# Start-up phase reworked: gain vector loading, tensor-engine warm-up matmuls, and the order of the first normalisation, transposes and weight splits

A Trainium2 kernel in Tile, reviewed for correctness before it was run.

## The reference

~~~python
import jax, jax.numpy as jnp
from jax import lax
import numpy as np
D_MODEL = 1024
BATCH = 1
SEQ = 256
DEPTH = 2
GRID_W = 64
PLE_DIM = 256
EPS = 1e-6
GLA_HEADS = 4
GLA_DK = 128
GLA_DV = 256
GLA_KEY = GLA_HEADS * GLA_DK
GLA_VAL = GLA_HEADS * GLA_DV
GLA_RANK = 16
GLA_TAU = 16.0
GLA_CHUNK = 64
ATTN_HEADS = 8
ATTN_KV_HEADS = 2
HEAD_DIM = 128
ATTN_Q = ATTN_HEADS * HEAD_DIM
ATTN_KV = ATTN_KV_HEADS * HEAD_DIM
Q_BLOCK = 128
ROPE_THETA = 10000.0
ROPE_AXIS_DIM = HEAD_DIM // 2
FFN_HIDDEN = -(-8 * D_MODEL // (3 * 256)) * 256
IN_SPLITS = (GLA_KEY, GLA_KEY, GLA_VAL, GLA_VAL, GLA_RANK, GLA_RANK,
             ATTN_Q, ATTN_KV, ATTN_KV, D_MODEL, D_MODEL)
IN_WIDTH = sum(IN_SPLITS)
kernel_name = "hybrid_gla_axialrope_gqa_encoder"
def rms_norm(x, g):
    xf = x.astype(jnp.float32)
    y = xf * lax.rsqrt(jnp.mean(xf * xf, axis=-1, keepdims=True) + EPS)
    return (y * g.astype(jnp.float32)).astype(x.dtype)
def axial_rope_tables(seq_len):
    rows = seq_len // GRID_W
    row = jnp.repeat(jnp.arange(rows, dtype=jnp.float32), GRID_W)
    col = jnp.tile(jnp.arange(GRID_W, dtype=jnp.float32), rows)
    inv = ROPE_THETA ** (-jnp.arange(0, ROPE_AXIS_DIM, 2, dtype=jnp.float32) / ROPE_AXIS_DIM)
    ang = jnp.stack([row[:, None] * inv, col[:, None] * inv], axis=1)
    return jnp.cos(ang), jnp.sin(ang)
def apply_axial_rope(x, cos, sin):
    b, s, h, d = x.shape
    xr = x.astype(jnp.float32).reshape(b, s, h, 2, 2, d // 4)
    c = cos[None, :, None]
    sn = sin[None, :, None]
    x1, x2 = xr[..., 0, :], xr[..., 1, :]
    out = jnp.stack([x1 * c - x2 * sn, x2 * c + x1 * sn], axis=-2)
    return out.reshape(b, s, h, d).astype(x.dtype)
def gla_chunked(q, k, v, log_a):
    b, s, h, dk = q.shape
    dv = v.shape[-1]
    n = s // GLA_CHUNK
    c = GLA_CHUNK
    def chunks(t):
        return t.reshape(b, n, c, h, t.shape[-1]).transpose(1, 0, 3, 2, 4)
    q, k, v, la = chunks(q), chunks(k), chunks(v), chunks(log_a)
    cum = jnp.cumsum(la, axis=3)
    last = cum[:, :, :, -1:, :]
    q_dec = q * jnp.exp(cum)
    k_intra = k * jnp.exp(-cum)
    k_state = k * jnp.exp(last - cum)
    mask = jnp.tril(jnp.ones((c, c), dtype=bool))
    scores = jnp.where(mask, jnp.einsum('nbhid,nbhjd->nbhij', q_dec, k_intra), 0.0)
    o_intra = jnp.einsum('nbhij,nbhjv->nbhiv', scores, v)
    def step(state, xs):
        qd, ks, vc, lst = xs
        o = jnp.einsum('bhid,bhdv->bhiv', qd, state)
        state = state * jnp.exp(lst[:, :, 0, :])[..., None] + jnp.einsum('bhjd,bhjv->bhdv', ks, vc)
        return state, o
    s0 = jnp.zeros((b, h, dk, dv), jnp.float32)
    _, o_inter = lax.scan(step, s0, (q_dec, k_state, v, last))
    o = o_intra + o_inter
    return o.transpose(1, 0, 3, 2, 4).reshape(b, s, h, dv)
def gqa_attention(q, k, v):
    b, s, hq, hd = q.shape
    hkv = k.shape[2]
    g = hq // hkv
    nb = s // Q_BLOCK
    qb = q.reshape(b, nb, Q_BLOCK, hkv, g, hd).transpose(1, 0, 2, 3, 4, 5)
    scale = hd ** -0.5
    def block(qblk):
        sc = jnp.einsum('bqkgd,bskd->bkgqs', qblk, k).astype(jnp.float32) * scale
        pr = jax.nn.softmax(sc, axis=-1).astype(v.dtype)
        return jnp.einsum('bkgqs,bskd->bqkgd', pr, v)
    out = lax.map(block, qb)
    return out.transpose(1, 0, 2, 3, 4, 5).reshape(b, s, hq * hd)
def hybrid_layer(h, p_i, cos, sin, g_mix_pre, w_in, w_alpha_up, b_alpha, g_gla_out,
                 g_q_norm, g_k_norm, w_o_gla, w_o_attn, w_out, g_mix_post,
                 g_ffn_pre, w_ffn_in, w_ffn_out, g_ffn_post, w_ple_proj, w_ple_gate, g_ple_post):
    b, s, _ = h.shape
    f32 = jnp.float32
    u = rms_norm(h, g_mix_pre)
    offsets = np.cumsum(IN_SPLITS)[:-1].tolist()
    (gq, gk, gv, gg, ra_f, ra_b, aq, ak, av, gate_a, gate_b) = jnp.split(u @ w_in, offsets, axis=-1)
    qh = gq.astype(f32).reshape(b, s, GLA_HEADS, GLA_DK) * (GLA_DK ** -0.5)
    kh = gk.astype(f32).reshape(b, s, GLA_HEADS, GLA_DK)
    vh = gv.astype(f32).reshape(b, s, GLA_HEADS, GLA_DV)
    la_f = (jax.nn.log_sigmoid(ra_f.astype(f32) @ w_alpha_up[0].astype(f32) + b_alpha[0].astype(f32))
            / GLA_TAU).reshape(b, s, GLA_HEADS, GLA_DK)
    la_b = (jax.nn.log_sigmoid(ra_b.astype(f32) @ w_alpha_up[1].astype(f32) + b_alpha[1].astype(f32))
            / GLA_TAU).reshape(b, s, GLA_HEADS, GLA_DK)
    o_f = gla_chunked(qh, kh, vh, la_f)
    o_b = gla_chunked(qh[:, ::-1], kh[:, ::-1], vh[:, ::-1], la_b[:, ::-1])[:, ::-1]
    o_gla = rms_norm(o_f + o_b, g_gla_out).reshape(b, s, GLA_VAL).astype(h.dtype)
    branch_a = (o_gla * jax.nn.silu(gg)) @ w_o_gla
    q = apply_axial_rope(rms_norm(aq.reshape(b, s, ATTN_HEADS, HEAD_DIM), g_q_norm), cos, sin)
    k = apply_axial_rope(rms_norm(ak.reshape(b, s, ATTN_KV_HEADS, HEAD_DIM), g_k_norm), cos, sin)
    v = av.reshape(b, s, ATTN_KV_HEADS, HEAD_DIM)
    branch_b = gqa_attention(q, k, v) @ w_o_attn
    mixed = jax.nn.sigmoid(gate_a) * branch_a + jax.nn.sigmoid(gate_b) * branch_b
    h = h + rms_norm(mixed @ w_out, g_mix_post)
    gate, up = jnp.split(rms_norm(h, g_ffn_pre) @ w_ffn_in, 2, axis=-1)
    h = h + rms_norm((jax.nn.silu(gate) * up) @ w_ffn_out, g_ffn_post)
    e = p_i @ w_ple_proj
    h = h + rms_norm(jax.nn.sigmoid(h @ w_ple_gate) * e, g_ple_post)
    return h
def setup_inputs(seed: int = 0) -> dict:
    key = jax.random.key(seed)
    ks = jax.random.split(key, 24)
    f32 = jnp.float32
    def w(k, shape, fan_in):
        return jax.random.normal(k, shape, f32) * (fan_in ** -0.5)
    def gain(k, shape):
        return 1.0 + 0.05 * jax.random.normal(k, shape, f32)
    return {
        "x": jax.random.normal(ks[0], (BATCH, SEQ, D_MODEL), f32),
        "p": jax.random.normal(ks[1], (DEPTH, BATCH, SEQ, PLE_DIM), f32),
        "g_mix_pre": gain(ks[2], (DEPTH, D_MODEL)),
        "w_in": w(ks[3], (DEPTH, D_MODEL, IN_WIDTH), D_MODEL),
        "w_alpha_up": w(ks[4], (DEPTH, 2, GLA_RANK, GLA_KEY), GLA_RANK),
        "b_alpha": 1.0 + 0.1 * jax.random.normal(ks[5], (DEPTH, 2, GLA_KEY), f32),
        "g_gla_out": gain(ks[6], (DEPTH, GLA_DV)),
        "g_q_norm": gain(ks[7], (DEPTH, HEAD_DIM)),
        "g_k_norm": gain(ks[8], (DEPTH, HEAD_DIM)),
        "w_o_gla": w(ks[9], (DEPTH, GLA_VAL, D_MODEL), GLA_VAL),
        "w_o_attn": w(ks[10], (DEPTH, ATTN_Q, D_MODEL), ATTN_Q),
        "w_out": w(ks[11], (DEPTH, D_MODEL, D_MODEL), D_MODEL),
        "g_mix_post": gain(ks[12], (DEPTH, D_MODEL)),
        "g_ffn_pre": gain(ks[13], (DEPTH, D_MODEL)),
        "w_ffn_in": w(ks[14], (DEPTH, D_MODEL, 2 * FFN_HIDDEN), D_MODEL),
        "w_ffn_out": w(ks[15], (DEPTH, FFN_HIDDEN, D_MODEL), FFN_HIDDEN),
        "g_ffn_post": gain(ks[16], (DEPTH, D_MODEL)),
        "w_ple_proj": w(ks[17], (DEPTH, PLE_DIM, D_MODEL), PLE_DIM),
        "w_ple_gate": w(ks[18], (DEPTH, D_MODEL, D_MODEL), D_MODEL),
        "g_ple_post": gain(ks[19], (DEPTH, D_MODEL)),
    }
def reference(x, p, g_mix_pre, w_in, w_alpha_up, b_alpha, g_gla_out, g_q_norm, g_k_norm,
              w_o_gla, w_o_attn, w_out, g_mix_post, g_ffn_pre, w_ffn_in, w_ffn_out,
              g_ffn_post, w_ple_proj, w_ple_gate, g_ple_post):
    cos, sin = axial_rope_tables(x.shape[1])
    h = x
    for i in range(DEPTH):
        h = hybrid_layer(h, p[i], cos, sin, g_mix_pre[i], w_in[i], w_alpha_up[i], b_alpha[i],
                         g_gla_out[i], g_q_norm[i], g_k_norm[i], w_o_gla[i], w_o_attn[i],
                         w_out[i], g_mix_post[i], g_ffn_pre[i], w_ffn_in[i], w_ffn_out[i],
                         g_ffn_post[i], w_ple_proj[i], w_ple_gate[i], g_ple_post[i])
    return h
_drawn_inputs = setup_inputs
def setup_inputs(seed=0):
    import zlib
    import numpy as np
    out = dict(_drawn_inputs(seed))
    spreads = {}
    factors = {'g_q_norm': 6.007, 'g_k_norm': 6.474}
    for name, (base, spread) in spreads.items():
        noise = np.random.default_rng([zlib.crc32(name.encode()), seed]).standard_normal(out[name].shape)
        drawn = base * np.exp(spread * noise) if base else spread * noise
        out[name] = __import__('jax').numpy.asarray(drawn.astype(out[name].dtype))
    for name, factor in factors.items():
        out[name] = (out[name] * factor).astype(out[name].dtype)
    return out
~~~

## The kernel before

This version passed the check below.

Parts that the change does not touch are left out, as marked.

~~~python
import math
from contextlib import ExitStack, nullcontext
from itertools import chain
import concourse.bass as bass
import concourse.tile as tile
from concourse import mybir
from concourse._compat import with_exitstack
from concourse.masks import make_identity
F32 = mybir.dt.float32
F32R = mybir.dt.float32r
BF16 = mybir.dt.bfloat16
AF = mybir.ActivationFunctionType
ALU = mybir.AluOpType
AX = mybir.AxisListType
P = 128
T = 256
D = 1024
DEPTH = 2
EPS = 1e-6
SCRATCH = 1024
AHEAD, EMPTY, EMPTY_FIRST = 400, 100, 1600
WAIT, WAIT_FIRST, WAIT_NEXT, WAIT_H, WAIT_FFN, WAIT_MIX = 6, 4, 9, 5, 4, 3
W = dict(r=5, z=6, s0=4, s=3, s1=9, o0=1, o=1, k=4, q=3, a0=1, a1=4, a2=4, a3=1, g=6)
STEPS_FIRST = "00 10 01 11 02 12 03 13".split()
STEPS = "00 01 02 10 03 11 12 13".split()
HIDDEN = 2816
NBLK = HIDDEN // 256
FFN = "uu12u34u5u67" "uo12o34o5o67" "poo12o345o67"
PLAIN, PAIRS = (4, 5, 10), (2, 6, 8)
OUT = (0, 1, 2, 3, 4, 5, 10, 6, 7, 8, 9)
WAIT_PAIR, WAIT_LAST = 9, (3, 4)
UNIT = 2112
RQ = ((0, 288), (288, 672), (672, 1056))
C_GQ, C_GK, C_GV, C_GG, C_RA = 0, 512, 1024, 2048, 3072
C_AQ, C_AK, C_GA, C_GB = 3104, 4128, 4640, 5664
@with_exitstack
def trunk_kernel(ctx: ExitStack, tc: tile.TileContext, a: dict, out: bass.AP):
    nc = tc.nc
    PSUM = bass.MemoryType.PSUM
    cp = ctx.enter_context(tc.tile_pool(name="cp", bufs=1))
    rawp = ctx.enter_context(tc.tile_pool(name="rawp", bufs=2))
    wp = ctx.enter_context(tc.tile_pool(name="wp", bufs=4))
    bigp = ctx.enter_context(tc.tile_pool(name="bigp", bufs=9))
    b4p = ctx.enter_context(tc.tile_pool(name="b4p", bufs=10))
    smp = ctx.enter_context(tc.tile_pool(name="smp", bufs=4))
    accp = ctx.enter_context(tc.tile_pool(name="accp", bufs=8, space=PSUM))
    uid = [0]
    part = ["start"]
    def nm(s):
        uid[0] += 1
        return f"{s}_{part[0]}_{uid[0]}"
    def big(dt=F32):
        return bigp.tile([P, 2048], dt, tag="big", name=nm("big"))
    def mid(dt=F32):
        return b4p.tile([P, 1024], dt, tag="mid", name=nm("mid"))
    def acc():
        return accp.tile([P, 512], F32, tag="acc", name=nm("acc"))
    def aux():
        return accp.tile([P, 512], F32, tag="acc", name=nm("aux"))
    def t512():
        return smp.tile([P, 512], F32, tag="t512", name=nm("t512"), bufs=5)
    def small(n, tag, bufs=None):
        return smp.tile([P, n], F32, tag=tag, name=nm(tag), **({"bufs": bufs} if bufs else {}))
    def mm(o, lhsT, rhs, start, stop):
        return nc.tensor.matmul(o, lhsT, rhs, start=start, stop=stop)
    def mm3(o, l, r, start, stop):
        (lh, ll), (rh, rl) = l, r
        mm(o, lh, rh, start, False)
        mm(o, lh, rl, False, False)
        mm(o, ll, rh, False, stop)
    def vmul(out, in0, in1):
        nc.vector.tensor_tensor(out=out, in0=in0, in1=in1, op=ALU.mult)
    def vsub(out, in0, in1):
        nc.vector.tensor_tensor(out=out, in0=in0, in1=in1, op=ALU.subtract)
    def split(hi, lo, src):
        nc.scalar.copy(hi, src)
        vsub(lo, src, hi.bitcast(F32))
    h = cp.tile([P, 2, D], F32, tag="h", name="h")
    line = {}
    def on(e, f, *args, **kw):
        with tc.issue_after(line[e].ins) if e in line else nullcontext():
            line[e] = f(*args, **kw)
    grow = mid()[0:1, :]
    on("dma", nc.sync.dma_start, grow, a["g_mix_pre"][0].unsqueeze(0))
    def load_x(hf):
        for j in range(2):
            c = slice(j * 512, (j + 1) * 512)
            on("dma", nc.sync.dma_start, h[:, hf, c], a["x"][0, hf * P : (hf + 1) * P, c])
    ident = cp.tile([P, P], F32, tag="ident", name="ident")
    make_identity(nc, ident)
    neghalf = cp.tile([P, 8], F32, tag="neghalf", name="neghalf")
    nc.gpsimd.memset(neghalf, -0.5)
    def unit(w, kh, c0):
        return lambda t: [
            (
                t[:, :2048].rearrange("p (k c) -> p k c", c=512),
                w[kh * 512 : (kh + 1) * 512, c0 : c0 + 512].rearrange("(k p) c -> p k c", p=P),
            )
        ]
    def unit_gate_up(w, kh, b):
        return lambda t: [
            (
                t[:, :2048].rearrange("p (k c) -> p k c", c=512)[:, :, s * 256 : (s + 1) * 256],
                w[kh * 512 : (kh + 1) * 512, s * HIDDEN + b * 256 : s * HIDDEN + (b + 1) * 256].rearrange(
                    "(k p) c -> p k c", p=P
                ),
            )
            for s in range(2)
        ]
    def unit_rows(w, n, c0=0, c1=D, parts=1):
        if parts == 2:
            return lambda t: [
                (t[:, k * (c1 - c0) : (k + 1) * (c1 - c0)], w[(2 * n + k) * P : (2 * n + k + 1) * P, c0:c1])
                for k in range(2)
            ]
        return lambda t: [
            (
                t[:, : 2 * (c1 - c0)].rearrange("p (k c) -> p k c", k=2),
                w[n * 256 : (n + 1) * 256, c0:c1].rearrange("(k p) c -> p k c", p=P),
            )
        ]
    plan = []
    for l in range(DEPTH):
        w = a["w_in"][l]
        plan += [unit_rows(w, n, C_RA, C_RA + 1056, 2 if l + n == 0 else 1) for n in range(4)]
        for c0 in (C_AK, C_GQ, C_GK, C_GV, C_GV + 512, C_GG, C_GG + 512, C_GA, C_GA + 512, C_GB, C_GB + 512):
            plan += [unit(w, kh, c0) for kh in range(2)]
        for j in range(2):
            for wo in (a["w_o_gla"][l], a["w_o_attn"][l]):
# ... lines 130 to 137 left out
        for x in FFN.replace("p", ""):
            if x == "1":
                pair = pairs.pop(0)
            plan.append(plains.pop(0) if x == "u" else outs.pop(0) if x == "o" else (pair, int(x)))
        plan += outs
        plan += [unit_rows(a["w_ple_proj"][l], 0)]
        plan += [unit(a["w_ple_gate"][l], kh, j * 512) for kh in range(2) for j in range(2)]
    class Load:
        def __init__(self, make, own=None, waits=False):
            self.make, self.own, self.waits, self.raw, self.n = make, own, waits, None, 0
        def start(self):
            if self.own:
                self.raw = self.own()
            else:
                self.raw = rawp.tile([P, UNIT], F32, tag="raw", name=nm("raw"))
            return self.make(self.raw)
    class Stream:
        def __init__(self, depth):
# ... lines 156 to 158 left out
            for item in plan:
                if callable(item):
                    x = Load(item)
                    self.loads.append(x)
                    self.jobs.append(lambda x=x: self.plain(x))
                else:
                    units, n = item
                    if n == 1:
                        b11, b12, b21, b22 = units
                        x, z = (Load(b, lambda tag=tag: self.lent(tag), tag == "wh") for b, tag in ((b11, "wh"), (b12, "wl")))
                        y, q = Load(b22, big), Load(b21)
                        pairs[id(units)] = x, y, z, q
                        self.loads += [x, y, z]
                    if n == 5:
                        self.loads.append(q)
                    self.jobs.append(lambda p=pairs[id(units)], n=n: self.step(n, *p))
        def lent(self, tag):
            if tag == "wh":
                self.held += 1
                self.lend = False
            return wp.tile([P, UNIT], F32R, tag=tag, name=nm("lent")).bitcast(F32)
        def load(self, between=lambda: None):
            self.room += 1
            self.start(between)
        def start(self, between=lambda: None):
            while self.loads and (self.lend or not self.loads[0].waits) and (self.loads[0].own or self.room):
                x = self.loads.pop(0)
                self.room -= not x.own
                moves = x.start()
                for dst, src in moves:
                    if self.open:
                        nc.sync.dma_start(dst, src)
                    else:
                        on("dma", nc.sync.dma_start, dst, src)
                    between()
                x.n = sum(math.prod(dst.shape[1:]) for dst, _ in moves)
        def put(self, x, parts=2):
            wh = wp.tile([P, UNIT], F32R, tag="wh", name=nm("wh"))
            wl = wp.tile([P, UNIT], F32R, tag="wl", name=nm("wl"))
            self.ready.append((wh, wl))
            self.held += 1
            cuts = [slice(j * x.n // parts, (j + 1) * x.n // parts) for j in range(parts)]
            return [(wh[:, c], wl[:, c], x.raw[:, c]) for c in cuts]
        def pieces(self):
            return self.jobs.pop(0)()
        def plain(self, x):
            return self.put(x)
# ... lines 206 to 208 left out
        def step(self, n, x, y, z, q):
            c = slice(0, 2048)
            if n == 1:
                self.made(x)
                nc.vector.tensor_tensor(out=x.raw[:, c], in0=x.raw[:, c], in1=z.raw[:, c], op=ALU.add)
            elif n == 2:
                self.made(y)
                nc.vector.tensor_tensor(out=z.raw[:, c], in0=z.raw[:, c], in1=y.raw[:, c], op=ALU.add)
            elif n == 3:
                self.made(x)
                nc.vector.tensor_tensor(out=x.raw[:, c], in0=x.raw[:, c], in1=y.raw[:, c], op=ALU.add)
            elif n == 4:
                self.made(z)
            elif n == 5:
                self.made(x)
                nc.vector.tensor_tensor(out=x.raw[:, c], in0=x.raw[:, c], in1=q.raw[:, c], op=ALU.add)
            elif n == 6:
                self.made(q)
            else:
                self.load()
                self.made(x)
                self.held -= 1
                self.lend = True
        def fill(self):
            while self.open and self.held < self.depth and self.jobs:
                pieces = self.jobs.pop(0)()
                for piece in pieces or ():
                    split(*piece)
                if pieces:
                    self.load()
        def take(self):
            self.fill()
            return self.ready.pop(0)
        def done(self, n=1):
            self.held -= n
# ... lines 244 to 246 left out
    def gain(v, t, n):
        nc.sync.dma_start(t[:, :n], v.unsqueeze(0).broadcast_to([P, n]))
        return t[:, :n]
    class Task:
# ... lines 251 to 254 left out
        def go(self):
# ... lines 256 to 258 left out
            if self.left is None:
                self.over = True
                tasks.remove(self)
        def need(self):
# ... lines 263 to 270 left out
    class Split:
        def __init__(self):
            self.t = {}
            self.makers = {0: [], 1: []}
        def at(self, k, n, t0, tn):
            if k // 4 not in self.t:
                self.t[k // 4] = big(F32R).rearrange("p (k s t) -> p k s t", s=2, t=T)
# ... lines 278 to 309 left out
    def row_rstd(parts, behind=None):
        ss, junk = small(3, "ss"), t512()
        for j, src in enumerate(parts):
            n = src.shape[-1]
            if j == 2 and behind is not None:
                last_square[0] = nc.vector.scalar_tensor_tensor(
                    out=junk[:, :n], in0=src, scalar=1.0 / 1024.0, in1=src, op0=ALU.mult, op1=ALU.mult,
                    accum_out=ss[:, j : j + 1],
                )
            else:
                with tc.issue_after(behind.ins) if j and behind is not None else nullcontext():
                    last_square[0] = nc.scalar.activation(
                        junk[:, :n], src, AF.Square, scale=1.0 / 32.0, accum_out=ss[:, j : j + 1]
                    )
        r = small(1, "rstd")
        with in_turn():
            if len(parts) == 3:
                nc.gpsimd.tensor_tensor(out=ss[:, 0:1], in0=ss[:, 0:1], in1=ss[:, 1:2], op=ALU.add)
            nc.gpsimd.tensor_scalar(
                out=r, in0=ss[:, 0:1], scalar1=ss[:, len(parts) - 1 : len(parts)], scalar2=EPS,
                op0=ALU.add, op1=ALU.add,
            )
        last_pow[0] = nc.gpsimd.tensor_tensor(out=r, in0=r, in1=neghalf[:, 0:1], op=ALU.pow)
        return r
    def scale_gain(out, in0, r, g):
        nc.vector.scalar_tensor_tensor(out=out, in0=in0, scalar=r, in1=g, op0=ALU.mult, op1=ALU.mult)
    def halves(t):
        return [t[:, j * 512 : (j + 1) * 512] for j in range(2)]
    def turn_in(sp, x, hf, wait, plain=None):
        def turn():
            yield wait
            for j, y in enumerate(halves(x)):
                transpose_in(sp, y, 4 * j, 4, hf, plain and plain[j])
        sp.makers[hf].append(Task(turn(), part[0]))
    def pre_norm(g, hf, sp, wait=WAIT, plain=None):
        x, gs = halves(h[:, hf, :]), halves(g)
        with tc.high_priority(AHEAD):
            xn = mid()
            r = row_rstd(x)
            for j, y in enumerate(halves(xn)):
                scale_gain(y, x[j], r, gs[j])
        turn_in(sp, xn, hf, wait, plain)
    def post_norm_add(parts, g, hf, behind=None, store=None):
        with tc.high_priority(AHEAD):
            yt = mid()
            r = row_rstd(parts, behind)
            cuts, c = [], 0
            for src in parts:
                cuts.append(slice(c, c + src.shape[-1]))
                c += src.shape[-1]
            for j, (src, c) in enumerate(zip(parts, cuts)):
                with tc.issue_after(last_square[0].ins) if j and len(parts) == 3 and behind is not None else nullcontext():
                    vmul(yt[:, c], src, g[:, c])
            for c in cuts if store else (slice(0, 512), slice(512, 1024)):
                x = h[:, hf, c]
                nc.vector.scalar_tensor_tensor(out=x, in0=yt[:, c], scalar=r, in1=x, op0=ALU.mult, op1=ALU.add)
                if store:
                    store(c)
    def amode(o, sp, hf, k0, w, first, last, c0=0):
        wh, wl = (t[:, :2048].rearrange("p (k c) -> p k c", c=512)[:, :, c0 : c0 + o.shape[-1]] for t in w)
        sp.need(hf, k0)
        for k in range(4):
            mm3(o, sp.tok(k0 + k, hf), (wh[:, k, :], wl[:, k, :]), first and k == 0, last and k == 3)
            if k % 2 and (k == 3 or o.shape[-1] == 512):
                tick()
    def wmode(os_, sp, k0, w, first, last):
        wh, wl = (t[:, :2048].rearrange("p (k c) -> p k c", c=512) for t in w)
        for hf in range(2):
            sp.need(hf, k0)
        for f in range(4):
            o = os_[f // 2][:, (f % 2) * T : (f % 2 + 1) * T]
            s = slice(f * P, (f + 1) * P)
            for k in range(4):
                mm3(
                    o, (wh[:, k, s], wl[:, k, s]), sp.all(k0 + k),
                    first and k == 0 and f % 2 == 0, last and k == 3 and f % 2 == 1,
                )
            tick()
    def times(o, act, first=True):
        wh, wl = (t[:, :2048].rearrange("p (k c) -> p k c", c=512) for t in ws.take())
        for k in range(4):
            (ah, al), h, lo = act(k), wh[:, k, :], wl[:, k, :]
            for n, (x, y) in enumerate(((ah, h), (ah, lo), (al, h))):
                nc.tensor.matmul(
                    o, x, y, start=first and k + n == 0, stop=k == 3 and n == 2, skip_group_check=not first
                )
            if k % 2:
                tick()
        ws.done()
    def sums(x):
        made = []
        def make():
# ... lines 402 to 409 left out
            for s in (a12, a22, a21, s2):
                parts = halves(mid(F32R))
                split(*parts, s)
                made.append([p.rearrange("p (k t) -> p k t", t=P) for p in parts])
                yield 1
        return made, Task(make(), part[0])
    def seven(sp, forms, gated):
        made, task = forms
        quad = lambda hf, j: lambda k: sp.tok(4 * j + k, hf)
        form = lambda i: lambda k: [p[:, k, :] for p in made[i]]
        def add(out, x, y):
            nc.vector.tensor_tensor(out=out, in0=x, in1=y, op=ALU.add)
        (p1, v), (p3, p7) = (halves(mid()) for _ in range(2))
        c11 = acc()
        times(c11, quad(0, 0))
        nc.scalar.copy(p1, c11)
        yield
        task.need()
        o = acc()
        times(o, form(0))
        nc.scalar.copy(p3, o)
        yield
        p5 = acc()
        times(p5, form(1))
        yield
        o = acc()
        times(o, form(2))
        nc.scalar.copy(p7, o)
        yield
        o = acc()
        times(o, form(3))
        vsub(v, o, p1)
# ... lines 442 to 453 left out
    def project_t(sp):
        o = [acc(), acc()]
        for kh in range(2):
            wmode(o, sp, kh * 4, ws.take(), kh == 0, kh == 1)
            ws.done()
        return o
    def project(sp):
        o = [acc(), acc()]
        for kh in range(2):
            w = ws.take()
# ... lines 464 to 467 left out
    def by_half(sp, then):
        us = {}
        for hf in range(2):
            o = [acc(), acc()]
            if hf == 1:
                o = [o[0], o[1][:, 0:256], acc()[:, 0:256]]
            for kh in range(2):
                for j in range(2):
                    if hf == 0:
                        us[kh, j] = ws.take()
                for j, t in enumerate(o):
                    amode(t, sp, hf, kh * 4, us[kh, min(j, 1)], kh == 0, kh == 1, 256 * (j == 2))
                    if hf == 1 and j != 1:
                        ws.done()
            then(hf, o)
    def rope_tables(l):
        ropes = []
        tab = mid()
        cosT, sinT = (tab[:, i * 256 : (i + 1) * 256].rearrange("p (s d) -> p s d", d=P) for i in range(2))
        nc.sync.dma_start(cosT, a["rope_cos"].rearrange("(s p) d -> p s d", p=P))
        nc.sync.dma_start(sinT, a["rope_sin"].rearrange("(s p) d -> p s d", p=P))
        for i, gname in enumerate(("g_q_norm", "g_k_norm")):
            gn = gain(a[gname][l], tab[:, 512 + i * P : 512 + (i + 1) * P], P)
            rt = small(512, f"rope{i}", 1)
            ct, sn = (t.rearrange("p (s d) -> p s d", d=P) for t in (rt[:, 0:256], rt[:, 256:512]))
            nc.gpsimd.tensor_tensor(out=ct, in0=cosT, in1=gn.unsqueeze(1).broadcast_to([P, 2, P]), op=ALU.mult)
            quad = lambda t: t.rearrange("p (x y i) -> p x y i", x=2, y=2)
            for y in range(2):
                for hf in range(2):
                    nc.gpsimd.tensor_tensor(
                        out=quad(sn[:, hf, :])[:, :, y, :],
                        in0=quad(sinT[:, hf, :])[:, :, y, :],
                        in1=quad(gn)[:, :, 1 - y, :],
                        op=ALU.mult,
                    )
            ropes.append((ct, sn))
        return ropes
    def up_weights(l):
        up = mid()[0:81, :].rearrange("p (d c) -> p d c", d=2)
        wup = mid(F32R)[0:81, :].rearrange("p (d c) -> p d c", d=2)
        nc.gpsimd.memset(up, 0.0)
        for r in (0, 32, 64):
            nc.sync.dma_start(up[r : r + 16], a["w_alpha_up"][l].rearrange("d r c -> r d c"))
            nc.sync.dma_start(up[r + 16 : r + 17], a["b_alpha"][l].unsqueeze(0))
        nc.scalar.copy(wup, up)
        vsub(wup[64:81], up[64:81], wup[64:81].bitcast(F32))
        return wup
    ones = mid()[0:1, 0:P]
    nc.gpsimd.memset(ones, 1.0)
    load_x(0)
    x1 = [lambda: load_x(1)]
    ws.load(lambda: x1 and x1.pop()())
    ws.load()
    unit_a, unit_b = ws.pieces()
    warm, gps = accp.tile([P, 512], F32, tag="acc", name="warm"), [aux(), aux()]
    def warm_up(n):
        for _ in range(n):
            on("pe", nc.tensor.transpose, warm[:, 0:P], ident, ident)
    warm_up(6)
    for dst, src in zip(gps, halves(grow)):
        on("pe", mm, dst, ones, src, True, True)
    warm_up(3)
    uT = Split()
    ss, rs, xn = [small(2, "ss") for _ in range(2)], [small(1, "rstd") for _ in range(2)], [mid(), mid()]
    hv = lambda hf, j: h[:, hf, j * 512 : (j + 1) * 512]
    def square(hf, j):
        on("act", nc.scalar.activation, t512(), hv(hf, j), AF.Square, scale=1.0 / 32.0, accum_out=ss[hf][:, j : j + 1])
    def rstd(hf):
        on("pool", nc.gpsimd.tensor_scalar,
           out=rs[hf], in0=ss[hf][:, 0:1], scalar1=ss[hf][:, 1:2], scalar2=EPS, op0=ALU.add, op1=ALU.add)
        on("pool", nc.gpsimd.tensor_tensor, out=rs[hf], in0=rs[hf], in1=neghalf[:, 0:1], op=ALU.pow)
        last_pow[0] = line["pool"]
    def normed(hf, k, n):
        c, cg = slice(k * P, (k + n) * P), slice(k % 4 * P, (k % 4 + n) * P)
        on("dve", nc.vector.scalar_tensor_tensor, out=xn[hf][:, c], in0=h[:, hf, c], scalar=rs[hf],
           in1=gps[k // 4][:, cg], op0=ALU.mult, op1=ALU.mult)
    def split_here(hi, lo, src):
        on("act", nc.scalar.copy, hi, src)
        on("dve", nc.vector.tensor_tensor, out=lo, in0=src, in1=hi.bitcast(F32), op=ALU.subtract)
    def turned(hf, k, n):
        ps = aux()
        for i in range(n):
            on("pe", nc.tensor.transpose, ps[:, i * P : (i + 1) * P], xn[hf][:, (k + i) * P : (k + i + 1) * P], ident)
        split_here(*uT.at(k, n, hf * P, P), ps[:, : n * P].rearrange("p (k t) -> p k t", t=P))
    def start():
        square(0, 0)
        square(0, 1)
        rstd(0)
        normed(0, 0, 2)
        split_here(*unit_a)
        square(1, 0)
        turned(0, 0, 2)
        normed(0, 2, 2)
        warm_up(4)
        square(1, 1)
        rstd(1)
        split_here(*unit_b)
        ws.load()
        normed(1, 0, 4)
        unit_c, unit_d = ws.pieces()
        yield 3
        turned(1, 0, 2)
        split_here(*unit_c)
        turned(0, 2, 2)
        split_here(*unit_d)
        turned(1, 2, 2)
        ws.load()
        for hf in range(2):
            normed(hf, 4, 4)
        yield 2
        for piece in ws.pieces():
            split_here(*piece)
        ws.load()
        ws.open = True
        ws.fill()
        yield WAIT_FIRST
        for hf in range(2):
            turned(hf, 4, 4)
    Task(start(), part[0])
    keep = cp.tile([P, 512], BF16, tag="keep", name="keep")
    nc.gpsimd.memset(keep, 1.0)
    nc.gpsimd.memset(keep.rearrange("p (c t) -> p c t", t=P)[:, :, 0:1], 0.0)
    raT = cp.tile([81, 2, T], F32R, tag="raT", name="raT")
    last_act, wup_next = None, None
    for l in range(DEPTH):
        part[0] = f"{l}rq"
        after_start = tc.issue_after(line["dma"].ins) if l == 0 else nullcontext()
        if l == 0:
            with after_start:
                ropes = rope_tables(0)
            wup = up_weights(0)
        if last_act is not None:
            with tc.issue_after(last_act.ins):
                lntab = nc.scalar.preload_act_table_set("natural_log_exp_and_others")
        else:
            lntab = nc.scalar.preload_act_table_set("natural_log_exp_and_others")
        def rope(src, n, tabs, hf, dst):
            ct, sn = tabs
            t2 = t512()
            hv = lambda t: t[:, : n * P].rearrange("p (h d) -> p h d", d=P)
            vmul(hv(dst), hv(src), ct[:, hf, :].unsqueeze(1).broadcast_to([P, n, P]))
            quad = lambda t: t.rearrange("p h (x y i) -> p h x y i", x=2, y=2)
            vmul(
                quad(hv(t2)),
                quad(hv(src))[:, :, :, ::-1, :],
                quad(sn[:, hf, :].unsqueeze(1)).broadcast_to([P, n, 2, 2, 32]),
            )
            nc.vector.tensor_tensor(out=hv(dst), in0=hv(dst), in1=hv(t2), op=ALU.add)
        def head_ss(src, n, junk, ss):
            for i in range(n):
                s = slice(i * P, (i + 1) * P)
                nc.scalar.activation(junk[:, s], src[:, s], AF.Square, accum_out=ss[:, i : i + 1])
        def put_ranks(o, hf):
            r = t512()[:, 0:192].rearrange("p (d r) -> p d r", d=2)
            nc.gpsimd.memset(r, 0.0)
            for c in (16, 80):
                nc.gpsimd.memset(r[:, :, c : c + 1], 1.0)
            src = o[:, 0:32].rearrange("p (d r) -> p d r", d=2)
            with tc.high_priority(EMPTY):
                nc.vector.tensor_copy(r[:, :, 0:16].bitcast(F32R), src)
                vsub(r[:, :, 32:48].bitcast(F32R), src, r[:, :, 0:16])
                nc.vector.tensor_copy(r[:, :, 64:80], r[:, :, 0:16])
            yield W["r"]
            ps = aux()
            for d in range(2):
                nc.tensor.transpose(ps[0:81, d * P : (d + 1) * P], r[:, d, 0:81], ident)
            nc.vector.tensor_copy(
                raT[:, :, hf * P : (hf + 1) * P], ps[0:81, 0 : 2 * P].rearrange("p (d t) -> p d t", d=2)
            )
        qrs, qss, ranks = [], [], []
        us = []
        for hf in range(2):
            qrs.append(mid())
            qss.append(small(8, "qss", 2))
        def put_q(hf, b, o):
            qr, ss = qrs[hf], qss[hf]
            with tc.high_priority(EMPTY if l else EMPTY_FIRST):
                if b == 0:
                    ranks.append(Task(put_ranks(o, hf), part[0]))
                c0, c1 = RQ[b]
                lo = 32 if b == 0 else 0
                n, hd = (c1 - c0 - lo) // P, max(c0 - 32, 0) // P
                src, dst = o[:, lo : c1 - c0], qr[:, hd * P : (hd + n) * P]
                head_ss(src, n, dst, ss[:, hd : hd + n])
                inv_sqrt(ss[:, hd : hd + n], n, 1.0, P * EPS)
                rope(src, n, ropes[0], hf, dst)
        def rq_step(o, hf, b, u):
            c0, c1 = RQ[b]
            uT.need(hf)
            for k in range(2):
                s = slice(k * 1056 + c0, k * 1056 + c1)
                mm3(
                    o[:, : c1 - c0], uT.tok(2 * u + k, hf), [t[:, s] for t in us[u]],
                    u == 0 and k == 0, u == 3 and k == 1,
                )
            tick()
        steps = [(int(x[0]), b, int(x[1])) for x in (STEPS if l else STEPS_FIRST) for b in range(3)]
        o = {}
        for n, (hf, b, u) in enumerate(steps):
            if u == len(us):
                us.append(ws.take())
            if (hf, b) not in o:
                o[hf, b] = acc()
            rq_step(o[hf, b], hf, b, u)
            if all(s[2] != u for s in steps[n + 1 :]):
# ... lines 673 to 678 left out
        def keys(o):
            krs = []
            for hf in range(2):
                with tc.high_priority(EMPTY):
# ... lines 683 to 686 left out
                    rope(o[hf], 2, ropes[1], hf, kr)
                    s = slice(hf * 256, (hf + 1) * 256)
                    split(avh[:, s], avl[:, s], o[hf][:, 256:512])
                    for i in range(2):
                        s = slice(i * P, (i + 1) * P)
                        nc.vector.tensor_scalar(
                            out=kr[:, s], in0=kr[:, s], scalar1=ss[:, i : i + 1], scalar2=None, op0=ALU.mult
                        )
                krs.append(kr)
            for hf in range(2):
                yield W["k"]
                ps = aux()
                for i in range(2):
                    s = slice(i * P, (i + 1) * P)
                    nc.tensor.transpose(ps[:, s], krs[hf][:, s], ident)
                kv = lambda t: t.rearrange("p (g t) -> p g t", t=T)[:, :, hf * P : (hf + 1) * P]
                split(kv(kTh), kv(kTl), ps[:, 0:256].rearrange("p (g t) -> p g t", t=P))
        keys = Task(keys(project(uT)), f"{l}kv")
        aT = Split()
        last_exp = [None]
        def softmax(g, hf, q):
            qh, ql, sc = q
            pr_ = mid().rearrange("p (h k) -> p h k", k=T)
            for b in range(2):
                s_ps = aux()
                for i in range(2):
                    hs = slice((2 * b + i) * P, (2 * b + i + 1) * P)
                    gs = slice(g * T, (g + 1) * T)
                    mm3(s_ps[:, i * T : (i + 1) * T], (qh[:, hs], ql[:, hs]), (kTh[:, gs], kTl[:, gs]), True, True)
                mx = small(2, "mx")
                nc.vector.tensor_reduce(
                    out=mx, in_=s_ps.rearrange("p (h k) -> p h k", k=T), axis=AX.X, op=ALU.max
                )
                nc.vector.scalar_tensor_tensor(
                    out=mx, in0=mx, scalar=-1.0, in1=sc[:, 2 * b : 2 * b + 2], op0=ALU.mult, op1=ALU.mult
                )
                sm = small(2, "sm")
                for i in range(2):
# ... lines 725 to 728 left out
                    )
                nc.vector.reciprocal(sm, sm)
                for i in range(2):
                    hd = 2 * b + i
                    nc.vector.tensor_scalar(
                        out=pr_[:, hd, :], in0=pr_[:, hd, :], scalar1=sm[:, i : i + 1], scalar2=None, op0=ALU.mult
                    )
            return pr_
        def turn_p(pr_):
            res = []
            for s in range(2):
                ps = aux()
                for i in range(4):
                    nc.tensor.transpose(ps[:, i * P : (i + 1) * P], pr_[:, i, s * P : (s + 1) * P], ident)
                pT = halves(mid(F32R))
                split(pT[0], pT[1], ps)
                res.append(pT)
            return res
        def attend(g):
            qs = []
            for hf in range(2):
                yield W["q"]
                ps = aux()
                for i in range(4):
                    hd = 4 * g + i
                    nc.tensor.transpose(ps[:, i * P : (i + 1) * P], qrs[hf][:, hd * P : (hd + 1) * P], ident)
                qh, ql = halves(mid(F32R))
                split(qh, ql, ps)
                qs.append((qh, ql, qss[hf][:, 4 * g : 4 * g + 4]))
            keys.need()
# ... lines 759 to 763 left out
            for hf in range(2):
                pT = turn_p(prs[hf])
                yield W["a2"]
                o = aux()
                for s in range(2):
                    vs = slice(s * 256 + g * P, s * 256 + (g + 1) * P)
                    mm3(o, (avh[:, vs], avl[:, vs]), pT[s], s == 0, s == 1)
                aT.put(o, 4 * g, 4, hf * P, P)
                yield W["a3"]
        def attention():
            for g_ in range(2):
                part[0] = f"{l}at{g_}"
                yield from attend(g_)
        attention = Task(attention(), f"{l}at")
        for hf in range(2):
            aT.makers[hf].append(attention)
# ... lines 780 to 782 left out
        for x in range(2):
            o = project_t(uT)
            for i in range(2):
                dst = qk[:, x, 2 * i : 2 * i + 2, :]
                src = o[i].rearrange("p (h t) -> p h t", t=T)
                if x == 0:
                    nc.scalar.activation(dst, src, AF.Copy, bias=0.0, scale=P**-0.5)
                else:
                    nc.scalar.copy(dst, src)
        part[0] = f"{l}gla"
        sc = []
# ... lines 794 to 895 left out
        v.extend(
            wp.tile([P, UNIT], F32R, tag=tag, name=nm("v"))[:, :2048].rearrange("p (s c) -> p s c", s=2)
# ... lines 898 to 935 left out
        for j in range(2):
            for br, src in enumerate((gT, aT)):
                for hf, o in enumerate(project(src)):
                    sl = [s[:, hf, j * 512 : (j + 1) * 512] for s in sgate]
                    vmul(sl[br], o, sl[br])
                    if br == 1:
                        nc.vector.tensor_tensor(out=sl[0], in0=sl[0], in1=sl[1], op=ALU.add)
                        def turn(src=sl[0], j=j, hf=hf):
                            yield WAIT_MIX
                            transpose_in(mixT, src, 4 * j, 4, hf)
# ... lines 946 to 959 left out
        us = [[ws.take() for _ in range(2)] for _ in range(2)]
        def turned(src, k, n, hf, wait=WAIT_FFN):
            def turn():
                yield wait
                transpose_in(hid, src, k, n, hf)
# ... lines 965 to 979 left out
        def block(b):
            sg = t512()
            o = [acc(), acc()]
            for kh in range(2):
# ... lines 984 to 987 left out
                if kh == 1:
                    for hf in range(2):
                        c = slice(hf * 256, (hf + 1) * 256)
                        nc.scalar.activation(sg[:, c], o[hf][:, 0:256], AF.Silu)
                        vmul(sg[:, c], o[hf][:, 256:512], sg[:, c])
                    def turn():
                        yield WAIT_FFN
                        ps = aux()
# ... lines 996 to 1110 left out
_INS = [
# ... lines 1112 to 1125 left out
def kernel(**inputs):
# ... lines 1127 to 1135 left out
    for name, arr in named:
        arr = _np.ascontiguousarray(arr)
        arrays[f"in_{name}_dram"] = arr
        aps[name] = nc.dram_tensor(
            f"in_{name}_dram", arr.shape, _mybir.dt.from_np(arr.dtype), kind="ExternalInput"
        ).ap()
    out = nc.dram_tensor("out_0_dram", (1, T, D), _mybir.dt.float32, kind="ExternalOutput").ap()
# ... lines 1143 to 1147 left out
~~~

## The change

The start of the kernel is rearranged so that the tensor engine warms up earlier and the first projection can begin sooner. The pre-mix gain is now broadcast to all partitions by DMA into an SBUF tile, in two pieces, which replaces a ones-matmul into two PSUM banks. Warm-up uses bf16 matmuls on the `keep` mask, which VectorE now fills first. The first weight unit is split in smaller column ranges, so that the ranks block of the first projection is ready before the rest.

~~~diff
--- before.py
+++ after.py
@@ -79,10 +79,14 @@
     line = {}
     def on(e, f, *args, **kw):
         with tc.issue_after(line[e].ins) if e in line else nullcontext():
             line[e] = f(*args, **kw)
-    grow = mid()[0:1, :]
-    on("dma", nc.sync.dma_start, grow, a["g_mix_pre"][0].unsqueeze(0))
+    keep = cp.tile([P, 512], BF16, tag="keep", name="keep")
+    on("dve", nc.vector.memset, keep, 1.0)
+    on("dve", nc.vector.memset, keep.rearrange("p (c t) -> p c t", t=P)[:, :, 0:1], 0.0)
+    gmix = mid()
+    def load_gain(c0, c1):
+        on("dma", nc.sync.dma_start, gmix[:, c0:c1], a["g_mix_pre"][0, c0:c1].unsqueeze(0).broadcast_to([P, c1 - c0]))
     def load_x(hf):
         for j in range(2):
             c = slice(j * 512, (j + 1) * 512)
             on("dma", nc.sync.dma_start, h[:, hf, c], a["x"][0, hf * P : (hf + 1) * P, c])
@@ -511,23 +515,20 @@
             nc.sync.dma_start(up[r + 16 : r + 17], a["b_alpha"][l].unsqueeze(0))
         nc.scalar.copy(wup, up)
         vsub(wup[64:81], up[64:81], wup[64:81].bitcast(F32))
         return wup
-    ones = mid()[0:1, 0:P]
-    nc.gpsimd.memset(ones, 1.0)
     load_x(0)
-    x1 = [lambda: load_x(1)]
-    ws.load(lambda: x1 and x1.pop()())
+    load_gain(0, 256)
+    load_x(1)
     ws.load()
-    unit_a, unit_b = ws.pieces()
-    warm, gps = accp.tile([P, 512], F32, tag="acc", name="warm"), [aux(), aux()]
+    load_gain(256, 1024)
+    ws.load()
+    (ah, al, a_raw), (bh, bl, b_raw) = ws.pieces()
+    warm = accp.tile([P, 512], F32, tag="acc", name="warm")
     def warm_up(n):
         for _ in range(n):
-            on("pe", nc.tensor.transpose, warm[:, 0:P], ident, ident)
-    warm_up(6)
-    for dst, src in zip(gps, halves(grow)):
-        on("pe", mm, dst, ones, src, True, True)
-    warm_up(3)
+            on("pe", mm, warm, keep[:, 0:P], keep, True, True)
+    warm_up(13)
     uT = Split()
     ss, rs, xn = [small(2, "ss") for _ in range(2)], [small(1, "rstd") for _ in range(2)], [mid(), mid()]
     hv = lambda hf, j: h[:, hf, j * 512 : (j + 1) * 512]
     def square(hf, j):
@@ -537,38 +538,43 @@
            out=rs[hf], in0=ss[hf][:, 0:1], scalar1=ss[hf][:, 1:2], scalar2=EPS, op0=ALU.add, op1=ALU.add)
         on("pool", nc.gpsimd.tensor_tensor, out=rs[hf], in0=rs[hf], in1=neghalf[:, 0:1], op=ALU.pow)
         last_pow[0] = line["pool"]
     def normed(hf, k, n):
-        c, cg = slice(k * P, (k + n) * P), slice(k % 4 * P, (k % 4 + n) * P)
+        c = slice(k * P, (k + n) * P)
         on("dve", nc.vector.scalar_tensor_tensor, out=xn[hf][:, c], in0=h[:, hf, c], scalar=rs[hf],
-           in1=gps[k // 4][:, cg], op0=ALU.mult, op1=ALU.mult)
+           in1=gmix[:, c], op0=ALU.mult, op1=ALU.mult)
     def split_here(hi, lo, src):
         on("act", nc.scalar.copy, hi, src)
         on("dve", nc.vector.tensor_tensor, out=lo, in0=src, in1=hi.bitcast(F32), op=ALU.subtract)
-    def turned(hf, k, n):
+    def turn(hf, k, n):
         ps = aux()
         for i in range(n):
             on("pe", nc.tensor.transpose, ps[:, i * P : (i + 1) * P], xn[hf][:, (k + i) * P : (k + i + 1) * P], ident)
-        split_here(*uT.at(k, n, hf * P, P), ps[:, : n * P].rearrange("p (k t) -> p k t", t=P))
+        return *uT.at(k, n, hf * P, P), ps[:, : n * P].rearrange("p (k t) -> p k t", t=P)
+    def turned(hf, k, n):
+        split_here(*turn(hf, k, n))
     def start():
-        square(0, 0)
-        square(0, 1)
+        first, rest = slice(0, 288), slice(288, 1056)
+        for hf in range(2):
+            for j in range(2):
+                square(hf, j)
         rstd(0)
         normed(0, 0, 2)
-        split_here(*unit_a)
-        square(1, 0)
         turned(0, 0, 2)
-        normed(0, 2, 2)
         warm_up(4)
-        square(1, 1)
+        split_here(ah[:, first], al[:, first], a_raw[:, first])
         rstd(1)
-        split_here(*unit_b)
+        normed(1, 0, 2)
+        split_here(ah[:, rest], al[:, rest], a_raw[:, rest])
+        split_here(bh[:, first], bl[:, first], b_raw[:, first])
+        split_here(bh[:, rest], bl[:, rest], b_raw[:, rest])
         ws.load()
-        normed(1, 0, 4)
         unit_c, unit_d = ws.pieces()
         yield 3
         turned(1, 0, 2)
+        normed(0, 2, 2)
         split_here(*unit_c)
+        normed(1, 2, 2)
         turned(0, 2, 2)
         split_here(*unit_d)
         turned(1, 2, 2)
         ws.load()
@@ -583,11 +589,8 @@
         yield WAIT_FIRST
         for hf in range(2):
             turned(hf, 4, 4)
     Task(start(), part[0])
-    keep = cp.tile([P, 512], BF16, tag="keep", name="keep")
-    nc.gpsimd.memset(keep, 1.0)
-    nc.gpsimd.memset(keep.rearrange("p (c t) -> p c t", t=P)[:, :, 0:1], 0.0)
     raT = cp.tile([81, 2, T], F32R, tag="raT", name="raT")
     last_act, wup_next = None, None
     for l in range(DEPTH):
         part[0] = f"{l}rq"
~~~

## The check

The check is the build for the chip, then a run in the instruction-level simulator with its race detector on. The run must end, and the outputs must be finite and agree with the reference within bounds. The ways it can end:

A. it passes
B. a data race: two accesses to the same memory (SBUF, PSUM or DRAM) that nothing orders, a PSUM bank conflict among them
C. a semaphore race: a wait that different increments can meet, or an increment or clear that is not ordered with a wait and can change what the wait sees
D. deadlock or hang: instructions wait on each other for ever, whether the build finds the cycle, the simulator stops, or the run times out
E. NaN or inf turns up in an output or on the way
F. wrong values: finite, but they differ from the reference by more than the check allows
G. a read of memory that was never written or still holds another tile's data, or an access out of bounds
H. the build refuses the kernel: no space, an operand or instruction that the hardware rules do not allow, or a check of the builder such as low-precision accumulation
I. the chip stops the program with an error

## The review, before the run

**Gain tile `gmix`.** It is written by two DMAs, columns 0:256 and 256:1024. It is read by `normed` as `in1=gmix[:, c]`.
- The calls are `(0,0,2)`, `(1,0,2)`, `(0,2,2)`, `(1,2,2)` and `(hf,4,4)`. They cover 0:256, 256:512 and 512:1024 for both halves, all inside the loaded range and all traced after the loads.
- The source form `.unsqueeze(0).broadcast_to(...)` is the one `gain` already uses.
- The old index `k % 4` into two banks is correctly replaced by the absolute column.
- All three tensor operands start at partition 0 in SBUF.

**Slots of `mid` (10).** The old order was grow, ones, xn0, xn1, tab, up, wup, qr0, qr1. The new one has eight: gmix, xn0, xn1, tab, up, wup, qr0, qr1. `gmix` now lives until `normed(1, 4, 4)`, which is traced at tick 3 of the first 24 steps. No eleventh `mid` is written before that point.

**PSUM slots (8).** Two `gps` banks are gone. In order of first write there are warm, the first transpose, three `o[0,b]` and three transposes, which makes eight. The three `o[1,b]` then reuse warm and the transposes already evacuated. This is looser than the version that passed.

**Warm-up.** `mm(warm, keep[:, 0:P], keep, True, True)` is K=128, M=128, N=512. The bf16 operands go to one fp32 bank of 2 KiB, which is legal.
- Each matmul is its own start/stop group, and nothing reads `warm`, as before.
- `keep` is completely set to 1.0 before its four zero columns are written. Both memsets are on VectorE and traced before the matmuls, so the RAW dependency on TensorE is tracked.
- Its later use as a mask sees the same contents.

**Raw and weight buffers.** `ws.load()` is still called twice before the first `pieces()`, and the third call comes after every read of the first raw tile. With `rawp` at 2 bufs, the third DMA waits for those splits. The splits depend on x, on gain columns 0:256 and on unit 0, and all of these are issued earlier on the same queue. No cycle arises.

**Split ranges.** `put` cuts 2112 columns into two of 1056. `first` is 0:288 and `rest` is 288:1056, applied to both pieces, so every column of `wh` and `wl` is written. `rq_step` reads `k * 1056 + c0`, which matches `RQ`.

**Order against ticks.** `uT` has no maker registered for `start()`, so the trace position must be right.
- Steps 0–2 need tokens 0–1 of half 0. They are made before `yield 3`.
- Step 3 needs half 1, made by `turned(1, 0, 2)` right after three ticks.
- Step 6 needs blocks 2–3. `normed(0, 2, 2)` and `normed(1, 2, 2)` each precede their `turned`, in that same segment.
- Step 12 needs blocks 4–5, the first of blocks 4–7, which are made after nine ticks.

**Engine chains.** Each `on` edge points backwards in trace order, and the data edges do too. ACT runs four squares and then the first transpose copy, which needs only `rstd(0)` and `normed(0, 0, 2)`. Four `t512` tiles fit in five.

**Python scope.** `turn` is rebound later in the mixing loop, and `turned` in the FFN part. `start()` finishes at tick 9 of layer 0, before either rebinding. `return *uT.at(...), ps[...]` yields the three arguments that `split_here` takes.

**Numerics.** The gain is now copied exactly by DMA, and the split arithmetic is unchanged.

The place that deserves the least trust is the tick-timed order of `normed` and `turned` for blocks 2–3, since no `need` guards it. It holds by the count above. A smaller doubt is a use of a removed name (`ones`, `grow`) in code not shown.

Chances: A 91%, B 1%, C 1%, D 2.5%, E 0.5%, F 1%, G 1%, H 1.5%, I 0.5%.

Forecast: A.

## The result

The version passed the check.

## An earlier try

An earlier version of this change read memory that it had not written, or went out of bounds:

~~~text
RuntimeError: Attempt to read data for sbuf tensor wh_start_4_99 (id: 13) accessed memory that's uninitialized
~~~

From that version to this one:

~~~diff
--- before.py
+++ after.py
@@ -559,31 +559,30 @@
                 square(hf, j)
         rstd(0)
         normed(0, 0, 2)
         turned(0, 0, 2)
         warm_up(4)
         split_here(ah[:, first], al[:, first], a_raw[:, first])
         rstd(1)
         normed(1, 0, 2)
         split_here(ah[:, rest], al[:, rest], a_raw[:, rest])
-        yield 1
-        turned(1, 0, 2)
         split_here(bh[:, first], bl[:, first], b_raw[:, first])
         split_here(bh[:, rest], bl[:, rest], b_raw[:, rest])
         ws.load()
         unit_c, unit_d = ws.pieces()
+        yield 3
+        turned(1, 0, 2)
         normed(0, 2, 2)
+        split_here(*unit_c)
         normed(1, 2, 2)
-        yield 3
         turned(0, 2, 2)
-        split_here(*unit_c)
+        split_here(*unit_d)
         turned(1, 2, 2)
-        split_here(*unit_d)
         ws.load()
         for hf in range(2):
             normed(hf, 4, 4)
         yield 2
         for piece in ws.pieces():
             split_here(*piece)
         ws.load()
         ws.open = True
         ws.fill()
~~~

## Which parts matter

Each of these was run through the same check:

- the change without its part at lines 570 to 589 (from `split_here(*unit_c)`) of the kernel before: produced NaN or inf ("NonfiniteError: aux_start_34_222 has 32768 nan elements, 100%")

## Why

The start-up code works by trace order. A value must be written in the trace before the `rq_step` that reads it, since `start()` is not registered as a maker of `uT` in the code shown, and the weight tiles carry no such guard at all. In the code shown, the `yield` counts set how `start()` is interleaved with the projection steps.

**Weight unit 0.** `ws.pieces()` returns the two cuts of one unit: columns 0:1056 (`ah`) and 1056:2112 (`bh`). Each step runs `for k in range(2)` and slices `k * 1056 + c0 : k * 1056 + c1`. The first step (half 0, block 0, u = 0) therefore reads `ah[:, first]` and also columns 1056:1344, which are `bh[:, first]`. In the passing version all four splits precede `yield 3`.

The earlier try had `yield 1` before `split_here(bh[:, first], bl[:, first], b_raw[:, first])`. One tick after the start, the first `rq_step` was already in the trace and the split was not. A read traced ahead of its write cannot be ordered behind it.

The run reported uninitialised memory in `wh_start_4_99`. Counting `nm` calls in the lines shown gives 1 for `gmix`, 2 and 3 for the two raw tiles, and 4 for the first `wh`. That is unit 0's high part, as this explanation requires.

**Weight unit 1.** It is first taken at index 6 (`01`, b = 0). Both of its cuts are split in the segment after `yield 3`, before index 3.

**Normalised blocks 2 and 3.** The old `normed(0, 2, 2)` and `normed(1, 0, 4)` were replaced by `normed(1, 0, 2)` and two later calls, `normed(0, 2, 2)` and `normed(1, 2, 2)`. Each stands before the `turned(hf, 2, 2)` that reads it, and `xn` is a tracked tile, so TensorE waits for VectorE.

The run without the part from line 570 produced NaN in `aux_start_34_222`, 32768 elements. That is 128 × 256, the output of one `turned` with n = 2. Counting names in the lines shown makes number 34 the buffer of `turned(0, 2, 2)` and 33 that of `turned(1, 0, 2)`. This fits a removed part that holds both new `normed` calls. Columns 256:512 of `xn[0]` were then never written.

**Gain.** `load_gain(0, 256)` covers the blocks 0–1 calls and `load_gain(256, 1024)` covers the rest. Both are traced before `start()`, so each `in1=gmix[:, c]` has a writer. Leaving out the second load would leave 768 columns unwritten (not run).

**`keep`.** Both memsets are now on VectorE, ahead of `warm_up(13)`. Had they stayed after `Task(start(), part[0])`, as in the kernel before, the warm-up would have had no filled operand (not run in isolation).

**Slots.** By first write, the eight PSUM slots hold `warm`, one transpose, three accumulators and three transposes. Two banks fewer are claimed than with `gps`. Raw slots: the third `ws.load()` follows every split of the first raw tile.

**Not settled.** `Task` is partly left out, and the bodies of `tick` and `uT.need` are not shown at all, so the tick arithmetic is read from the `yield` values and agrees with the runs. The left-out part also covers the removed `keep` lines, but the size and place of the NaN point to the transposes. No run isolates the gain loads, the warm-up change or the 288-column cut.

## On a chip

No chip run is shown, so whether thirteen warm-up matmuls lift the clock in time is open. The Trainium skill, page "TensorE: Matmul & The Clock Gate", says the activity window runs freely and is not aligned to the kernel's start, so the moment of the speed-up varies from run to run. Whether the new order is faster on a chip rests on nothing shown.

## The review in hindsight

The forecast was right. The deciding step was "Order against ticks", which placed the transposed blocks, and the two `normed` calls for blocks 2–3, against the step that first needs them. The review also named that place as deserving the least trust: "the tick-timed order of `normed` and `turned` for blocks 2–3, since no `need` guards it". The run with that part left out produced NaN in a transpose output of exactly this kind.

There is one real gap. "Split ranges" concludes that "every column of `wh` and `wl` is written", but asks only whether, not when. "Order against ticks" lists the tokens that steps 0–2 need and omits the weights. The earlier try failed there: with `yield 1` ahead of the `bh` splits, every column was still written, only after the first `rq_step` had read columns 1056:1344.

The code shows the missing check directly. `rq_step` loops over `k` in both cuts of the unit, so all of unit 0's block-0 columns, from `ah` and from `bh`, must be split before the first `yield`. In the version under review they are, so the conclusion stands.

## What to carry to other kernels

When code that yields is interleaved by ticks with its consumers, list for every consumer step all its operands, weights as well as activations, and check that each write is traced before that step. Coverage of every column is not enough: in the earlier try all columns had a writer, but one came a step too late. When one wide normalisation is split into several narrow calls, check that each later transpose has its own producer before it; leaving the new calls out gave a fully NaN transpose.
